# A change to a kernel

A Trainium2 kernel in raw Bass. Each change is traced through the code before it is run; then its result is given, and at the end why.

## The inputs

From the reference program:

~~~python
D_MODEL = 2048
BATCH = 1
SEQ = 256
DEPTH = 1
CHUNK = 64
N_MIXERS = 2
N_RWKV = (DEPTH + N_MIXERS - 1) // N_MIXERS
N_MAMBA = DEPTH // N_MIXERS
RWKV_HEAD = 64
RWKV_HEADS = D_MODEL // RWKV_HEAD
LORA_DECAY = 96
LORA_ICLR = 96
LORA_VALUE = 64
LORA_GATE = 256
GN_EPS = 64e-5
SSM_INNER = 2 * D_MODEL
SSM_HEAD = 64
SSM_HEADS = SSM_INNER // SSM_HEAD
SSM_GROUPS = 8
SSM_HPG = SSM_HEADS // SSM_GROUPS
SSM_STATE = 128
SSM_CONV = 4
SSM_BC = SSM_GROUPS * SSM_STATE
SSM_CONV_DIM = SSM_INNER + 2 * SSM_BC
SSM_PROJ = SSM_INNER + SSM_CONV_DIM + SSM_HEADS
FFN_HIDDEN = 5504
FFN_CONV = 3
RMS_EPS = 1e-6
N_MOD = 6
PLE_DIM = 256
ATTN_WIDTH = D_MODEL // 2
CONV_WIDTH = D_MODEL - ATTN_WIDTH
HEAD_DIM = 64
N_Q_HEADS = ATTN_WIDTH // HEAD_DIM
N_KV_HEADS = 4
GQA_GROUP = N_Q_HEADS // N_KV_HEADS
KV_WIDTH = N_KV_HEADS * HEAD_DIM
WINDOW = 128
BLOCK = 128
ROT_DIM = HEAD_DIM // 4
ROPE_THETA = 500000.0
CONV_K = 3
CONV_GROUPS = 16
EPS = 1e-6
NEG_INF = -1e30
def setup_inputs(seed=0):
    out = dict(first_inputs(seed))
    for name, value in second_inputs(seed + 1).items():
        if name != "x":
            out[name + "_2"] = value
    return out
def setup_inputs(seed=0):
    import zlib
    import numpy as np
    out = dict(_drawn_inputs(seed))
    spreads = {}
    factors = {'rwkv_w1': 4.282,
     'rwkv_w2': 4.278,
     'rwkv_a0': 3.441,
     'rwkv_ln_b': 8.0,
     'ffn_conv_b': 8.0,
     'norm_gain_2': 4.23,
     'q_norm_gain_2': 200.0,
     'k_norm_gain_2': 200.0,
     'attn_sinks_2': 64.0,
     'ple_gate_norm_gain_2': 198.5,
     'b_ple_gate_2': 200.0,
     'ple_norm_gain_2': 200.0,
     'w_ple_gate_2': 2.954}
    for name, (base, spread) in spreads.items():
        noise = np.random.default_rng([zlib.crc32(name.encode()), seed]).standard_normal(out[name].shape)
        drawn = base * np.exp(spread * noise) if base else spread * noise
        out[name] = jnp.asarray(drawn.astype(out[name].dtype))
    for name, factor in factors.items():
        out[name] = (out[name] * factor).astype(out[name].dtype)
    return out
~~~

## The kernel

This version passes the check below. Parts that the changes do not touch are left out, as marked.

~~~python
from contextlib import ExitStack
import numpy as np
import concourse.bass as bass
from concourse import mybir
F32 = mybir.dt.float32
F32R = mybir.dt.float32r
ACT = mybir.ActivationFunctionType
ALU = mybir.AluOpType
AX_X = mybir.AxisListType.X
D = 2048
S = 256
P = 128
NT = D // P
TT = S // P
CH = 64
NCH = S // CH
HD = 64
# ... lines 18 to 22 left out
BANKS = 4
KO = 12
E05 = float(np.exp(-0.5))
RMS_EPS, GN_EPS, NEG = 1e-6, 64e-5, -1e30
ROT, THETA, WINDOW = 16, 500000.0, 128
QH, KVH = 16, 4
PHASES = [("w1", 0, 1, 1, 0), ("a1", 0, 1, 1, 0), ("g1", 0, 2, 2, 0), ("k", NT - KO, NT - KO, NT - KO, 0),
          ("w2", 1, NT, NT, 0), ("a2", 1, NT, NT, 0), ("r", NT, NT, NT, 0), ("v", NT, NT, NT, 0), ("ada", 42, 0, 0, 0),
          ("g2", 2, NT, NT, 0),
          ("wo", NT, NT, 2 * NT, 1), ("fi", 2 * FT, 2 * FT, 4 * FT, 1), ("fo", 3 * NT, NT, 6 * NT, 1),
          ("pp", 2, 0, 0, 0), ("zk", 12, 12, 24, 1), ("zg", 8, 8, 16, 1), ("zc", 32, 32, 64, 1),
          ("zo", NT, NT, 2 * NT, 1), ("pg", NT, NT, 2 * NT, 1)]
UNITS = {p[0]: p[1] for p in PHASES}
UNIT, TILE, STEP, HALF, PART = {}, {}, {}, {}, {}
HALF_STEPS = []
_u = _t = _s = _h = _p = 0
for _name, _nu, _nt, _ns, _split in PHASES:
    UNIT[_name], TILE[_name], STEP[_name], HALF[_name], PART[_name] = _u, _t, _s, _h, _p
    _p += _nt * _split
    HALF_STEPS += [_s + _k + 1 for _k in range(2 * _nu * _split)]
    _u, _t, _s, _h = _u + _nu, _t + _nt, _s + _ns, _h + 2 * _nu * _split
# ... lines 44 to 52 stand in the diff
PARAM_COLS = [("ada_b", 96), ("ada_t", 96), ("n_mix_pre", NT), ("n_mix_post", NT), ("n_ffn_pre", NT),
              ("n_ffn_post", NT), ("mu", 6 * NT), ("w0", NT), ("a0", NT), ("k_k", NT), ("k_a", NT),
# ... lines 55 to 61 stand in the diff
    for name, w in cols:
        at[name] = (n, n + w)
        n += w
    return at, n
PCOL, NPARAM = columns(PARAM_COLS)
CCOL, NCONST = columns(CONST_COLS)
EARLY = CCOL["cos"][0]
ROW = KO * P + 2 * LORA + 2 * P
def constants():
    c = np.zeros((P, NCONST), np.float32)
    put = lambda name, a: c.__setitem__((slice(0, a.shape[0]), slice(*CCOL[name])), a)
    i, j = np.arange(P)[:, None], np.arange(P)[None, :]
    put("ident", (i == j).astype(np.float32))
# ... lines 75 to 80 stand in the diff
    put("eps", np.broadcast_to(np.array([RMS_EPS, GN_EPS], np.float32), (P, 2)))
    half = ROT // 2
    inv = np.power(np.float32(THETA), -np.arange(half, dtype=np.float32) * np.float32(2.0) / np.float32(ROT))
    ang = np.arange(S, dtype=np.float32)[None, :] * inv.astype(np.float32)[:, None]
    cos, sin, perm = np.ones((HD, S), np.float32), np.zeros((HD, S), np.float32), np.zeros((P, P), np.float32)
    cos[:half] = cos[half:ROT] = np.cos(ang)
    sin[:half] = sin[half:ROT] = np.sin(ang)
# ... lines 88 to 91 left out
    put("cos", np.concatenate([cos, cos]))
    put("sin", np.concatenate([sin, sin]))
    put("perm", perm)
    diag, prev = np.where(i >= j, 0.0, NEG), np.where(i + P - j < WINDOW, 0.0, NEG)
    put("amask", np.concatenate([diag, prev, diag], axis=1).astype(np.float32))
# ... lines 97 to 99 left out
        self.eng, self.sem, self.n, self.it, self.per = eng, sem, 0, None, 0
    def add(self, ins):
        self.n += 1
        ins.then_inc(self.sem, 1)
# ... lines 104 to 106 left out
    def sync(self):
        self.eng.wait_ge(self.sem, self.n if self.it is None else self.it * self.per + self.n)
# ... lines 109 to 115 left out
def build(nc, t, out, stage=99, dbg=None):
    with ExitStack() as ctx:
        def sb(name, shape):
            return ctx.enter_context(nc.sbuf_tensor(name, shape, F32))
        def sem(name):
            return ctx.enter_context(nc.semaphore(name))
        def param(name, i=None, n=1):
            a, b = PCOL[name]
            return prm[:, a:b] if i is None else prm[:, a + i:a + i + n]
        def param_at(name, off, i):
            return prm[:, bass.ds(PCOL[name][0] + off + i, 1)]
        def const(name):
            return cst[:, slice(*CCOL[name])]
        ring = sb("ring", [P, RING, 2048])
        prm = sb("prm", [P, NPARAM])
        cst = sb("cst", [P, NCONST])
        mod = sb("mod", [P, 96])
        omu = sb("omu", [P, 6 * NT])
        sc1 = sb("sc1", [P, NT])
# ... lines 135 to 146 stand in the diff
        pend = sb("pend", [P, NT, NCH])
        tmp = sb("tmp", [P, 1024])
        base = nc.sbuf_base
        def place(name, kib, shape, dt=F32):
# ... lines 151 to 153 left out
        bk_t = place("bk", 32, [P, 8192])
# ... lines 155 to 164 left out
        prob = place("prob", 64, [P, QH, 3 * P])
# ... lines 166 to 180 left out
        ps = ctx.enter_context(nc.psum_tensor("ps", [P, 8, 512], F32))
# ... lines 182 to 189 left out
        ld_ada = [[sem(f"ld_ada{q}_{j}") for j in range(6 - 4 * q)] for q in range(2)]
# ... lines 191 to 234 left out
        ar_rdy = sem("ar_rdy")
        c_g, e_g = sem("c_g"), sem("e_g")
        c_v, e_v = sem("c_v"), sem("e_v")
        c_bk, e_bk = sem("c_bk"), sem("e_bk")
        c_tt, e_tt = sem("c_tt"), sem("e_tt")
        c_r, e_r = sem("c_r"), sem("e_r")
        c_u, e_u = sem("c_u"), sem("e_u")
# ... lines 242 to 249 stand in the diff
        gn_b = sem("gn_b")
        gn_y = sem("gn_y")
        gn_add = sem("gn_add")
# ... lines 253 to 266 left out
        e_mm = sem("e_mm")
# ... lines 268 to 270 left out
        e_ev = sem("e_ev")
# ... lines 272 to 289 left out
        bk = bk_f.rearrange("p (i c a t) -> p i c a t", i=NT, c=NCH, a=2)
# ... lines 291 to 310 left out
        tt2 = flat_h.rearrange("p (n t) -> p n t", t=CH)
        flat_b = mixb[:].rearrange("p i s -> p (i s)")
        flat_c = cum[:].rearrange("p i s -> p (i s)")
# ... lines 314 to 320 stand in the diff
        pair = zb[:, 0:4096].rearrange("p (t s) -> p t s", s=CH)
        pair_2 = zb[:].rearrange("p (b m) -> p b m", b=2)
        st = tmp[:].rearrange("p (i v) -> p i v", v=HD)
        gab = flat_b.rearrange("p (n t) -> p n t", t=CH // 2)
        gab5 = gab.rearrange("p (e c i) t -> p e c i t", e=2, c=NCH)
        uv_e = uv.rearrange("p (i e v) -> p i e v", e=2, v=HD)
        gs4 = gs.rearrange("p (i e) t -> p i e t", e=2)
        def split64(a):
            return a.rearrange("p (c t) -> p c t", t=CH)
        def bk_tile(i, a):
            return bkv[:, bass.ds(i * NCH, NCH), a, :]
        def ar_tile(i, a):
            return split64(ar_n[:, bass.ds(i * 2 + a, 1), :].rearrange("p o s -> p (o s)"))
        def by_four(a):
            return a.rearrange("p (i c) t -> p i c t", c=NCH)
# ... lines 336 to 350 left out
        def _(sp):
            sp.dma_start(mixa[:].rearrange("p i s -> p (i s)"), t["x"]).then_inc(ld_x, 16)
            sp.dma_start(cst[:, 0:EARLY], t["const"][:, 0:EARLY]).then_inc(ld_cst, 16)
            sp.dma_start(cb[:], t["c"]).then_inc(ld_c, 16)
            sp.dma_start(prm[:], t["param"]).then_inc(ld_par, 16)
            def ada_pair(i):
                for j in range(2):
# ... lines 358 to 360 left out
                    sp.dma_start(ada_slot(0, s), t["ada"][i + NT * (1 - j)]).then_inc(ld_ada[0][s], 16)
# ... lines 362 to 370 left out
            sp.dma_start(cst[:, EARLY:], t["const"][:, EARLY:]).then_inc(ld_late, 16)
# ... lines 372 to 447 left out
        def _(pool):
            def ada(part):
# ... lines 450 to 466 left out
            pool.sem_inc(ar_rdy, 1)
            for q in range(4):
                pool.wait_ge(rexp, q + 1)
                r4 = ar_four(q, 1)
                nc.gpsimd.tensor_tensor(r4, r4, by_four(px[:, :, 1:CH + 1]), ALU.mult).then_inc(ar_rdy, 1)
# ... lines 472 to 481 left out
            for j in range(NT):
# ... lines 483 to 491 left out
                pool.dma_start(ada_w(j % 4), t["ada"][80 + j]).then_inc(ld_adw[j % 4], 16)
# ... lines 493 to 532 left out
        def _(pe):
            mm = nc.tensor.matmul
            ident = const("ident")
            def rms(k, sq, summed=0):
                ones = const("ones").to_broadcast([P, P])
                if summed:
                    pe.wait_ge(sq_acc, summed)
                    mm(ps[:, 7, 0:S], ones, sq_sum[:], start=True, stop=True).then_inc(rms_sum, 1)
# ... lines 541 to 549 left out
            def bank_free(tile, it=None, per=BANKS):
                if tile >= BANKS:
                    pe.wait_ge(tile_free, tile + 1 - BANKS if it is None else it * per + (tile + 1 - BANKS))
# ... lines 553 to 557 left out
            def project(name, act, k):
# ... lines 559 to 561 left out
                k_tiles(ring[:, u % RING], act, (TILE[name] + k) % BANKS).then_inc(pe_step, 1)
# ... lines 563 to 575 left out
            def project_split(name, x2, n, between=None, x_rdy=(), first_half=None):
                def one(k, it):
                    bank_free(TILE[name] + k, it)
                    for x in range(2):
# ... lines 580 to 582 left out
                        split_tiles(slot, 8, x2, 8 * x, (TILE[name] + k) % BANKS, x == 0, x == 1).then_inc(pe_step, 1)
# ... lines 584 to 594 left out
            def lora_out(name, width, kt, act, per_unit):
                for k in range(NT):
# ... lines 597 to 602 left out
                    for q in range(kt):
                        m = mm(ps[:, (TILE[name] + k) % BANKS, 0:S], w[:, q, o:o + P], act[q],
                               start=q == 0, stop=q == kt - 1)
                    m.then_inc(pe_step, 1)
            def head_spread(val, i, bank, col):
                for tt in range(TT):
                    m = spread_pair(val, tt * NH + 2 * i, bank, col + tt * P)
                return m
            def spread_pair(val, at_col, bank, col):
                for e in range(2):
# ... lines 613 to 618 stand in the diff
                    o = (c // 2) * NH + 2 * i
                    m = mm(ps[b:b + CH, bank, o:o + 2], src(i), const("blk2"), start=True, stop=True)
                return m
            def all_sums_by_head(src, bank):
                for tt in range(TT):
                    for i in range(NT):
                        m = mm(ps[:, bank, tt * NH + 2 * i:tt * NH + 2 * i + 2], src(i)[:, tt * P:(tt + 1) * P], const("blk2"),
                               start=True, stop=True)
                return m
# ... lines 628 to 630 left out
            for i in range(NT):
                pe.wait_ge(mix_b, 4 * (i + 1))
                pe.wait_ge(ld_row[i % RING], 16 * (i // RING + 1))
                for n, (name, o, m) in enumerate(hidden):
                    last = mm(ps[0:m, n // 2, (n % 2) * S:(n % 2 + 1) * S], ring[:, i % RING, o:o + m], mix_slot(name, i),
# ... lines 636 to 638 left out
                for m in range(KO):
                    last = mm(outer_bank(m), ring[:, i % RING, m * P:(m + 1) * P], mixb[:, i, :],
                              start=i == 0 and m % 2 == 0, stop=i == NT - 1, skip_group_check=True)
                last.then_inc(s1_step, 1)
            for k in range(NT - KO):
# ... lines 644 to 648 left out
                k_tiles(ring[:, (UNIT["k"] + k) % RING], mixb, (TILE["k"] + k) % BANKS).then_inc(pe_step, 1)
# ... lines 650 to 657 left out
            all_sums_by_head(lambda i: ar_i[:, i, 1, :], 4).then_inc(hs_sum, 1)
# ... lines 659 to 706 left out
            def t1_natural():
                pe.wait_ge(zero_rdy, 1)
                for b in range(4):
                    pe.wait_ge(e_tt, b + 5)
                    for s in range(8 * b, 8 * b + 8):
                        for o in (0, CH):
                            m = mm(ps[o:o + CH, 4 + b, s % 8 * CH:(s % 8 + 1) * CH], pair[o:o + CH, :, s],
                                   ident[o:o + CH, o:o + CH], start=True, stop=True)
                    m.then_inc(c_tt, 1)
            def a21_t1():
                pe.wait_ge(e_tt, 12)
                for n in range(2 * CH // 2):
                    for o in (0, CH):
                        m = mm(ps[o:o + CH, 4 + n // 16, n % 16 * HC:(n % 16 + 1) * HC], tt2[o:o + CH, n, :],
# ... lines 721 to 723 left out
            def t2_a21_t1():
                pe.wait_ge(e_tt, 16)
                for n in range(2 * CH // 2):
                    for o in (0, CH):
                        m = mm(ps[o:o + HC, 4 + n // 16, n % 16 * HC:(n % 16 + 1) * HC], xzp[o:o + CH, n, :],
                               tt2[o:o + CH, n, HC:CH], start=True, stop=True)
                    if n % 16 == 15:
# ... lines 731 to 742 stand in the diff
                elif k == 10:
                    t1_natural()
                elif k == 11:
                    a21_t1()
                elif k == 12:
                    t2_a21_t1()
            pe.wait_ge(ar_rdy, 5)
            pe.wait_ge(tile_free, TILE["g2"])
            pe.wait_ge(e_tt, 20)
            def grams(c, lo, hi):
                for g in range(lo, hi, 2):
                    if c:
                        pe.wait_ge(*((e_r, c), (e_u, 2 * c), (e_s, c), (e_y, c))[g // 2])
                    for n in range(4):
                        i = 2 * g + n
                        for e in range(2):
                            b = HD * e
                            m = mm(ps[:, GRAM_BANK[g + e], n * P:(n + 1) * P], bk[b:b + HD, i, c, :, :],
# ... lines 761 to 764 left out
            for c in range(NCH):
# ... lines 766 to 772 left out
                for i in range(NT):
# ... lines 774 to 777 left out
                    if i % 8 == 7:
                        m.then_inc(c_bk, 1)
# ... lines 780 to 802 left out
                for hh in range(NH):
                    i, b = hh // 2, HD * (hh % 2)
                    m = mm(at_head(hh, 4), tt2[b:b + CH, c * NT + i, :], rr[b:b + CH, i, :], start=True, stop=True)
                m.then_inc(c_u, 1)
                if c < NCH - 1:
# ... lines 808 to 812 left out
                if c < NCH - 1:
                    for hh in range(NH):
                        i, b = hh // 2, HD * (hh % 2)
                        m = mm(at_head(hh, 2), bkt[:, i, b:b + HD], uv[:, hh * HD:(hh + 1) * HD], start=True, stop=True)
                    m.then_inc(c_s, 1)
                for hh in range(NH):
                    m = mm(at_head(hh, 6), uv[:, hh * HD:(hh + 1) * HD], gs[:, hh, CH:P], start=c == 0 and hh % 16 < 2,
                           stop=True, skip_group_check=True)
                m.then_inc(c_y, 1)
                if c < NCH - 1:
                    grams(c + 1, 2, 8)
            def bonus(q):
# ... lines 825 to 831 stand in the diff
                if k % 8 == 0:
                    unit_in(u)
                bank_free(TILE["g2"] + k)
                w = ring[:, u % RING].rearrange("p (q m) -> p q m", q=2)
                for kk in range(2):
# ... lines 837 to 842 stand in the diff
            sums_by_head(NCH - 1, lambda i: y_sq[NCH - 1][:, i, :], 2).then_inc(hs_sum, 1)
            gate_tile(0)
            gate_tile(1)
            pe.wait_ge(hs_root, 2)
            pe.wait_ge(hs_rec, 2)
            for q in range(8):
                if q >= 2:
                    pe.wait_ge(gn_y, q - 1)
                for e in range(2):
                    m = head_spread(rs, 2 * q + e, 6 + q % 2, e * S)
                m.then_inc(gn_bc, 1)
                if q < 6:
                    bonus(q + 2)
                if q < 7:
                    gate_tile(2 * q + 2)
# ... lines 858 to 864 stand in the diff
                    bank_free(TILE["fo"] + k, it)
                    for x in range(6):
                        if k == 0:
                            pe.wait_ge(hid_rdy, min(FT, 8 * x + 8) + 2)
                        slot = half_in("fo", 6 * k + x, it, 3)
                        split_tiles(slot, min(8, FT - 8 * x), tiles_of(hid_pair), 8 * x,
                                    (TILE["fo"] + k) % BANKS, x == 0, x == 5).then_inc(pe_step, 1)
            rms(3, None, 2 * NT)
            x2 = tiles_of(x_pair)
            def head_sums(e):
                for tt in range(TT):
                    m = mm(ps[:, 4, tt * 32 + 2 * e:tt * 32 + 2 * e + 2], qsq[:, e, tt * P:tt * P + P],
                           const("blk2"), start=True, stop=True)
# ... lines 878 to 891 left out
            def after_zk(k):
                if k == 0:
                    p_pair(7)
                elif k == 1:
                    pe.wait_ge(zsq_sum, 3)
                    for i in range(4):
                        m = mm(ps[:, 7, 0:S], const("ones").to_broadcast([P, P]), zsq[:, 0, i * S:(i + 1) * S],
# ... lines 899 to 902 left out
                for e in new_heads(k):
                    if e == 1:
                        pe.wait_ge(rms_root, 5)
                    pe.wait_ge(tile_free, TILE["zk"] + e + 1)
# ... lines 907 to 911 left out
                    if e >= 2:
                        pe.wait_ge(at["rot"], e - 1)
                    mm(ps[:, 6 + e % 2, 0:S], const("perm"), qk[:, e, :], start=True, stop=True).then_inc(at["qk"], 1)
# ... lines 915 to 920 stand in the diff
            project_split("zk", x2, 12, after_zk, ((x_lo, 6), (x_lo, 8)), two_pairs)
            def scores(n):
                i, b = n // 2, HD * (n % 2)
# ... lines 924 to 928 left out
                bank = 4 + n % 4
                mm(ps[:, bank, 0:P], qk[b:b + HD, 2 + i, 0:P], qk[b:b + HD, kt, 0:P], start=True, stop=True)
                mm(ps[:, bank, P:3 * P], qk[b:b + HD, 2 + i, P:S], qk[b:b + HD, kt, :],
                   start=True, stop=True).then_inc(at["sc"], 1)
            def after_zg(k):
                if k == 0:
                    pe.wait_ge(tile_free, TILE["zk"] + 12)
                    for tt in range(TT):
                        for i in range(2):
                            m = nc.tensor.transpose(ps[:, 5, (2 * tt + i) * P:(2 * tt + i + 1) * P],
                                                    vfm[:, i, tt * P:(tt + 1) * P], ident)
# ... lines 940 to 953 left out
            def pv(n):
# ... lines 955 to 963 left out
                mm(o[:, P:S], vtok[:, 1, kv:kv + HD], p[:, 2 * P:3 * P], start=False, stop=True).then_inc(at["pv"], 1)
# ... lines 965 to 980 left out
            def after_zo(k):
                if k == 9:
                    pe.wait_ge(e_acc, NT)
                    mm(ps[:, 7, 0:S], const("ones").to_broadcast([P, P]), esum, start=True, stop=True).then_inc(rms_sum, 1)
# ... lines 985 to 990 left out
        def _(act):
# ... lines 992 to 994 left out
            def bank(t):
# ... lines 996 to 1001 left out
            def root(k):
# ... lines 1003 to 1005 left out
                A(rms_rt, ps[:, 7, 0:S], ACT.Sqrt, scale=1.0 / D, bias=const("eps")[:, 0:1]).then_inc(rms_root, 1)
            def mix(name):
                m = MIX[name]
                with act.Fori(0, NT // 4) as it:
                    for k in range(4):
                        i = it * 4 + k
                        A(at_tile(MIX_BUF[name], i), at_tile(h, i), ACT.Identity,
                          scale=omu[:, bass.ds(i + m * NT, 1)]).then_inc(mix_a, 1)
            phase = {p[0]: p for p in PHASES}
            def hi_part(name, j, it=None, rounds=1):
# ... lines 1016 to 1019 left out
                for x in range(2):
# ... lines 1021 to 1025 left out
                    A(whi[:, hf % WB, 0:m], ring[:, u % RING, 1024 * x:1024 * x + m], ACT.Copy).then_inc(w_hi, 1)
            def part_out(name, k, it=None):
# ... lines 1028 to 1030 left out
                A(part[:, (TILE[name] + k) % 4, :], ps[:, (TILE[name] + k) % BANKS, S:2 * S], ACT.Copy).then_inc(x_part, 1)
# ... lines 1032 to 1061 left out
            def evac(name, n, ops):
                _, nu, nt, ns, split = phase[name]
                s0, t0, q, per = STEP[name], TILE[name], ns // nt, nu // nt
                def one(k, it, last=False):
                    act.wait_ge(pe_step, s0 + q * (k + 1) if it is None else it * (4 * q) + (s0 + q * (k + 1)))
                    ops(k if it is None else it * 4 + k, bank(t0 + k)).then_inc(tile_free, 1)
# ... lines 1068 to 1083 left out
            for i in range(NT):
# ... lines 1085 to 1090 left out
                for name in "wagk":
                    A(mix_slot(name, i), h[:, i, :], ACT.Identity,
                      scale=omu[:, MIX[name] * NT + i:MIX[name] * NT + i + 1]).then_inc(mix_a, 1)
# ... lines 1094 to 1097 left out
            act.sem_inc(tile_free, 2)
# ... lines 1099 to 1120 left out
            def r_tile(k, it=None):
                act.wait_ge(pe_step, STEP["r"] + k + 1 if it is None else it * 4 + (STEP["r"] + k + 1))
                i = k if it is None else it * 4 + k
                A(ar_tile(i, 1), split64(bank(TILE["r"] + k)), ACT.Copy).then_inc(tile_free, 1)
            for q in range(4):
# ... lines 1126 to 1129 left out
                A(pxq[:, :, 1:CH + 1], split64(c4), ACT.Exp, scale=-E05)
                A(tmq[:, 0:1024], c4, ACT.Exp, scale=E05).then_inc(pw_rdy, 1)
                act.wait_ge(pw_rdy, q + 1)
                A(pend[:, 4 * q:4 * q + 4, :].rearrange("p i c -> p (i c)"), pxq[:, :, CH], ACT.Copy)
# ... lines 1134 to 1136 left out
            for half in range(2):
                for g in range(4):
                    act.wait_ge(gab_tr, 4 * half + g + 1)
                    A(pair[:, 32 * half + 8 * g:32 * half + 8 * g + 8, :].rearrange("p t s -> p (t s)"),
                      ps[:, 4 + g, :], ACT.Copy).then_inc(pair_rdy, 1)
# ... lines 1142 to 1145 left out
            for q in range(4):
                act.wait_ge(ar_rdy, q + 1)
                A(px[:, :, 1:CH + 1], split64(flat_c[:, 1024 * q:1024 * (q + 1)]), ACT.Exp, scale=-E05).then_inc(rexp, 1)
            act.wait_ge(ar_rdy, 5)
            HC = CH // 2
# ... lines 1151 to 1159 stand in the diff
                    if k < 10:
                        r0 = 32 * (k - 8) + 8 * b
                        A(tt2.rearrange("p n t -> p t n")[:, r0:r0 + 8, :], ps[:, 4 + b, :].rearrange("p (t n) -> p t n", t=8),
                          ACT.Copy).then_inc(e_tt, 1)
# ... lines 1164 to 1166 left out
                    for o in (0, CH):
                        if k == 10:
                            m = A(t1p.rearrange("p n s -> p s n")[o:o + HC, 8 * b:8 * b + 8, :],
                                  ps[o:o + HC, 4 + b, :].rearrange("p (s n) -> p s n", s=8), ACT.Copy)
                        elif k == 11:
                            m = A(xzp[o + HC:o + CH, n16, :], ps[o + HC:o + CH, 4 + b, :].rearrange("p (n s) -> p n s", s=HC),
                                  ACT.Copy)
                        else:
                            m = A(tt2[o:o + HC, n16, HC:CH], ps[o:o + HC, 4 + b, :].rearrange("p (n s) -> p n s", s=HC),
                                  ACT.Copy)
                    m.then_inc(e_tt, 1)
            for c in range(NCH):
                for x in range(2):
                    act.wait_ge(c_v, 2 * c + x + 1)
                    A(uv[CH:P, 1024 * x:1024 * (x + 1)], ps[0:CH, 2 * x:2 * x + 2, :].rearrange("p b n -> p (b n)"),
                      ACT.Copy).then_inc(e_v, 1)
                for x in range(2):
                    act.wait_ge(c_bk, 2 * c + x + 1)
                    A(bkt[:, 8 * x:8 * x + 8, :].rearrange("p i m -> p (i m)"),
                      ps[:, 4 + 2 * x:6 + 2 * x, :].rearrange("p b n -> p (b n)"), ACT.Copy).then_inc(e_bk, 1)
                act.wait_ge(c_r, 2 * c + 1)
                A(rr.rearrange("p i v -> p (i v)"), ps[:, 0:2, :].rearrange("p b n -> p (b n)"), ACT.Copy).then_inc(e_r, 1)
                act.wait_ge(c_u, c + 1)
                A(uv_e[0:CH, :, 1, :], ps[CH:P, 4:6, :].rearrange("p b n -> p (b n)").rearrange("p (i v) -> p i v", v=HD),
                  ACT.Copy).then_inc(e_u, 1)
# ... lines 1192 to 1194 left out
                A(ar[:, :, c, 0, :], y_new, ACT.Copy).then_inc(e_y, 1)
            act.wait_ge(hs_sum, 2)
            A(rt[:], ps[:, 2, 0:64], ACT.Sqrt, scale=1.0 / HD, bias=const("eps")[:, 1:2]).then_inc(hs_root, 1)
            def y_hi_part(n):
                act.wait_ge(tile_free, TILE["g2"] + 4 * n + 4)
                A(yhi[:, 4 * n:4 * n + 4, :], yc[:, 4 * n:4 * n + 4, :], ACT.Copy).then_inc(y_hi, 1)
            for q in range(8):
                act.wait_ge(gn_v, q + 1)
# ... lines 1203 to 1209 stand in the diff
            y_hi_part(3)
            def raw_and_square(dst, sq=mixb, gates=None):
                def ops(i, b):
                    if gates is None:
                        A(at_tile(dst, i), b, ACT.Copy)
# ... lines 1215 to 1268 left out
            def p_out(k):
                act.wait_ge(e_mm, k + 1)
                A(ee_0[:, 2 * k:2 * k + 2, :].rearrange("p i s -> p (i s)"), ps[:, 4 + k % 3, :], ACT.Copy).then_inc(e_ev, 1)
            def scaled_hi(i, gain):
                A(xhi[:, i, :], xr[:, i, :], ACT.Identity, scale=param(gain, i)).then_inc(x_hi, 1)
# ... lines 1274 to 1284 left out
            def k_ops(i):
                b = join_in("zk", i)
                if i >= 10:
                    A(vfm[:, i - 10, :], b, ACT.Copy).then_inc(tile_free, 1)
# ... lines 1289 to 1291 left out
            for k in range(12):
# ... lines 1293 to 1304 left out
                if k == 11:
                    act.wait_ge(at["sum"], 1)
                    A(rt[:].rearrange("p (a n) -> p a n", a=2)[:, :, 0:20],
                      ps[:, 4, 0:64].rearrange("p (a n) -> p a n", a=2)[:, :, 0:20], ACT.Sqrt, scale=1.0 / HD,
                      bias=const("eps")[:, 0:1]).then_inc(at["root"], 1)
                part_out("zk", k)
            for k in range(8):
# ... lines 1312 to 1317 left out
                if k == 1:
                    act.wait_ge(v_tr, 1)
                    A(vtok[:].rearrange("p a s -> p (a s)"), ps[:, 5, :], ACT.Copy).then_inc(v_cp, 1)
                part_out("zg", k)
            def exps(n):
                row = prob[:, n, :]
                A(row[:, 0:P], row[:, 0:P], ACT.Exp, bias=nmax[:, n:n + 1], accum_out=den[:, n:n + 1])
# ... lines 1325 to 1331 stand in the diff
                A(tmp[:, 3 * S:4 * S], join_in("zc", 4 * i + 3), ACT.Tanh, scale=0.5).then_inc(cv_silu, 1)
            def conv_hi(i):
                act.wait_ge(cz, i + 1)
                if i == 0:
                    act.wait_ge(at["sc"], QH)
                A(cvhi[:, i, :], tmp[:, 0:S], ACT.Copy).then_inc(cv_hi, 1)
            for k in range(32):
# ... lines 1339 to 1342 left out
                elif k % 4 == 0:
                    conv_end(i - 1)
                elif k % 4 == 1 and i:
                    conv_hi(i - 1)
                elif k % 4 == 2:
                    act.wait_ge(at["cp"], i + 1)
                    A(tmp[:, S:2 * S], tmp[:, 2 * S:3 * S], ACT.Identity, scale=param("cw", 16 + i)).then_inc(cv_act, 1)
                if k == 6:
                    act.wait_ge(at["max"], 1)
                if 6 <= k < 6 + QH:
                    exps(k - 6)
                n = k - 13
                if 0 <= n < QH:
# ... lines 1356 to 1358 left out
                    A(ptr[:, n % 2, :], ps[:, 4 + n % 2, 0:3 * P], ACT.Copy).then_inc(at["tre"], 1)
# ... lines 1360 to 1382 left out
            def gate(k):
                if k >= 4:
                    act.wait_ge(x_done, 2 * NT + k - 3)
                A(tmp[:, (k % 4) * S:(k % 4 + 1) * S], join_in("pg", k), ACT.Sigmoid,
                  bias=param("b_gate", k)).then_inc(tile_free, 1)
# ... lines 1388 to 1400 left out
        def _(dve):
# ... lines 1402 to 1417 left out
            def lo_part(name, j, it=None, rounds=1):
                u = UNIT[name] + j
                n = 2048 if name != "fo" or j % 3 < 2 else (FT - 32) * P
                for x in range(2):
# ... lines 1422 to 1424 left out
                    V.tensor_tensor(wlo[:, hf % WB, 0:m], ring[:, u % RING, 1024 * x:1024 * x + m],
                                    whi[:, hf % WB, 0:m].bitcast(F32), ALU.subtract).then_inc(w_lo, 1)
            def join(name, k, it=None):
# ... lines 1428 to 1430 left out
                return V.tensor_tensor(o, ps[:, (TILE[name] + k) % BANKS, 0:S], o, ALU.add).then_inc(joined, 1)
# ... lines 1432 to 1447 left out
            def split_x(src, hi, lo, ready, base, sem_done, pieces=range(4)):
                for q in pieces:
                    dve.wait_ge(ready, base + 4 * (q + 1))
                    own(V.tensor_copy(hi[:, 4 * q:4 * q + 4, :], src[:, 4 * q:4 * q + 4, :]))
                    V.tensor_tensor(lo[:, 4 * q:4 * q + 4, :], src[:, 4 * q:4 * q + 4, :],
                                    hi[:, 4 * q:4 * q + 4, :].bitcast(F32), ALU.subtract).then_inc(sem_done, 1)
# ... lines 1454 to 1522 left out
            for i in range(NT):
# ... lines 1524 to 1527 left out
                V.tensor_tensor(ar_tile(i, 1), ar_tile(i, 0), ar_tile(i, 0), ALU.mult).then_inc(k_sq, 1)
            with dve.Fori(0, NT // 4) as it:
                for k in range(4):
                    dve.wait_ge(tile_free, it * 4 + (TILE["w2"] + k + 1))
                    c_i = at_tile(cum, it * 4 + k)
                    V.tensor_tensor_scan(c_i, const("smask"), c_i, 0.0, ALU.mult, ALU.add).then_inc(cum_rdy, 1)
# ... lines 1534 to 1567 left out
            def ada_ring(j):
                u = RV_UNIT["ada", j]
# ... lines 1570 to 1575 left out
            for r in range(1, HC):
# ... lines 1577 to 1579 left out
                for (lo, hi, _), o in zip(cuts, rooms):
                    own.add(V.tensor_tensor(o, ta[:, :, lo:r, lo:hi].rearrange("p b s j -> p b j s"),
                                            ta[:, :, r, lo:r].unsqueeze(2).to_broadcast([P, 2, hi - lo, r - lo]),
                                            ALU.mult))
                own.sync()
                for (lo, hi, _), o in zip(cuts, rooms):
# ... lines 1586 to 1597 stand in the diff
                for g in range(8):
                    dve.wait_ge(c_g, 8 * c + g + 1)
                    if c and g == 0:
                        dve.wait_ge(c_y, c)
                    V.tensor_tensor(gs4[:, g // 2 * 4:g // 2 * 4 + 4, g % 2, :],
                                    ps[:, GRAM_BANK[g], :].rearrange("p (n t) -> p n t", t=P),
# ... lines 1604 to 1609 stand in the diff
                if c == NCH - 1:
                    break
                dve.wait_ge(c_s, c + 1)
                s_new = ps[:, 2:4, :].rearrange("p b n -> p (b n)").rearrange("p (i v) -> p i v", v=HD)
# ... lines 1614 to 1619 left out
            own.add(V.tensor_tensor(res_gate[:, 0:NT], mod[:, 2 * NT:3 * NT], param("n_mix_post"), ALU.mult))
            own.sync()
            dve.sem_inc(gates_rdy, 1)
# ... lines 1623 to 1633 left out
            def gated_y(q):
                dve.wait_ge(gn_add, q + 1)
                for i in range(2 * q, 2 * q + 2):
                    dve.wait_ge(pe_step, STEP["g2"] + i + 1)
                    V.tensor_tensor(yc[:, i, :], yc[:, i, :], ps[:, (TILE["g2"] + i) % BANKS, 0:S], ALU.mult).then_inc(tile_free, 1)
            def y_lo_part(n):
                dve.wait_ge(y_hi, n + 1)
                V.tensor_tensor(ylo[:, 4 * n:4 * n + 4, :], yc[:, 4 * n:4 * n + 4, :],
                                yhi[:, 4 * n:4 * n + 4, :].bitcast(F32), ALU.subtract).then_inc(y_lo, 1)
# ... lines 1643 to 1663 left out
            dve.sem_inc(gates_rdy, 1)
# ... lines 1665 to 1667 left out
            V.scalar_tensor_tensor(sc1[:], mod[:, 4 * NT:5 * NT], 1.0, param("n_ffn_pre"), ALU.add, ALU.mult).then_inc(mod_rdy, 1)
# ... lines 1669 to 1678 left out
            def gated(j, it, k0):
# ... lines 1680 to 1685 left out
                V.tensor_tensor(at_tile(hidlo, j), g, hi.bitcast(F32), ALU.subtract).then_inc(hid_rdy, 1)
# ... lines 1687 to 1705 left out
            dve.sem_inc(hid_rdy, 2)
# ... lines 1707 to 1725 left out
            for k in range(12):
# ... lines 1727 to 1739 left out
                for e in new_heads(k):
                    dve.wait_ge(at["qk"], e + 1)
                    own.add(V.tensor_tensor(tmp[:, (e % 2) * S:(e % 2 + 1) * S], ps[:, 6 + e % 2, 0:S], const("sin"), ALU.mult))
                    own(V.tensor_tensor(qk[:, e, :], qk[:, e, :], const("cos"), ALU.mult))
                    V.tensor_tensor(qk[:, e, :], qk[:, e, :], tmp[:, (e % 2) * S:(e % 2 + 1) * S], ALU.add).then_inc(at["rot"], 1)
            def masked(n):
                dve.wait_ge(at["sc"], n + 1)
                for a, b, o in ((0, P, n), (P, 3 * P, QH + n)):
                    m = V.tensor_tensor_reduce(out=prob[:, n, a:b], in0=ps[:, 4 + n % 4, a:b], in1=const("amask")[:, a:b],
                                               scale=HD ** -0.5, scalar=3 * NEG, op0=ALU.add, op1=ALU.max,
                                               accum_out=nmax[:, o:o + 1])
# ... lines 1751 to 1760 left out
                    masked(2 * (k - 6) + 1)
            def maxima():
                sink2 = param("sink").unsqueeze(1).to_broadcast([P, 2, QH])
# ... lines 1764 to 1778 stand in the diff
                                            den[:, n].unsqueeze(2).to_broadcast([P, 4, P]), ALU.mult))
                else:
                    d = den[:, QH + 4 * g:QH + 4 * g + 4]
# ... lines 1782 to 1787 left out
            def conv_mid(i):
                dve.wait_ge(cv_act, 2 * FT + i + 1)
                own(V.scalar_tensor_tensor(yv[:, 1:S], u[:, 0:S - 1], param("cw", 8 + i), yv[:, 1:S], ALU.mult, ALU.add))
                own(V.scalar_tensor_tensor(yv[:, 2:S], u[:, 0:S - 2], param("cw", i), yv[:, 2:S], ALU.mult, ALU.add))
# ... lines 1792 to 1797 left out
            def conv_lo(i):
                dve.wait_ge(cv_hi, i + 1)
                V.tensor_tensor(cvlo[:, i, :], tmp[:, 0:S], cvhi[:, i, :].bitcast(F32), ALU.subtract).then_inc(at["cc"], 1)
            for k in range(32):
# ... lines 1802 to 1813 left out
                if k >= 15 and k % 2 == 1 and k < 31:
# ... lines 1815 to 1819 left out
                    V.tensor_tensor(avlo[:, n, :], o, avhi[:, n, :].bitcast(F32), ALU.subtract).then_inc(at["gs"], 1)
                join_scaled("zc", k)
                if k % 4 == 1:
# ... lines 1823 to 1825 left out
                    dve.sem_inc(tile_free, 2)
# ... lines 1827 to 1850 left out
            def gate(k):
                dve.wait_ge(tile_free, TILE["pg"] + k + 1)
                g = tmp[:, (k % 4) * S:(k % 4 + 1) * S]
                V.scalar_tensor_tensor(g, ee[:, k, :], param("n_ple", k), g, ALU.mult, ALU.mult).then_inc(gate_e, 1)
# ... lines 1855 to 1875 left out
def lay_out(a):
# ... lines 1877 to 1893 left out
    par = {
# ... lines 1895 to 1901 left out
        "kg": np.tile(f["k_norm_gain_2"][0], 2)[:, None],
        "sink": np.tile(f["attn_sinks_2"][0][heads][None, :], (P, 1)), "cw": vec(f["conv_w_2"][0].reshape(-1)),
# ... lines 1904 to 1940 left out
~~~

## The check

Each version is built for the chip and then run in the instruction-level simulator with its race detector on. The run must end, and the outputs must be finite and agree with the reference within bounds. A version can fail by a data race, a semaphore race, a deadlock, NaN or inf, wrong values, a read of memory that it has not written, or a refusal by the build. The simulator fills memory that was never written with NaN and refuses most reads of bytes that still belong to an earlier tile. The race detector takes semaphore waits and drains, with what follows from them, as order. Queue order serves between TensorE's matmuls and transposes, except in the row-tile case below; on another engine it does not order a compute instruction's write after an earlier compute instruction's read, whatever the distance. It also counts as data races, when nothing orders them, two engines on one PSUM bank and 32-partition quadrant, reads included; two matmuls from different row tiles of one tiling mode into one bank and quadrant; and two Pool instructions in which different Q7 cores both read or both write the same 16 partitions, the cores being counted from each operand's start partition. A wait on an engine's compute instruction covers its earlier compute instructions. Most reads of SBUF or PSUM bytes last written under another tensor's name are refused, padding included.

## Change 1, to the kernel above

~~~diff
--- before.py
+++ after.py
@@ -44,9 +44,9 @@
 WB = 4
 RV = [("r", k) for k in range(NT)]
 for _k in range(NT):
-    RV += [("v", _k)] + [("ada", len(RV) - NT - _k + _j) for _j in range(0 if _k < 5 else 1 if _k < 8 else 3 if _k == 8 else 2)]
+    RV += [("v", _k)] + [("ada", len(RV) - NT - _k + _j) for _j in range(0 if _k < 4 else 1 if _k == 4 else 3 if _k == 8 else 2)]
 RING_DOTS = len(RV) - 2 * NT
-SCAN_DOTS = (6, 6, 6, 4)
+SCAN_DOTS = (4, 6, 6, 2)
 RV += [("ada", RING_DOTS + _k) for _k in range(sum(SCAN_DOTS))]
 RV_UNIT = {x: UNIT["r"] + j for j, x in enumerate(RV)}
 assert len(RV) == 74 and len(RV_UNIT) == 74
@@ -55,7 +55,7 @@
               ("r_k", NT), ("ln_w", NT), ("ln_b", NT), ("fcw", 3 * 2 * FT), ("fcb", 2 * FT),
               ("n2", NT), ("qg", 1), ("kg", 1), ("sink", QH), ("cw", 3 * 8), ("n_gate", NT),
               ("b_gate", NT), ("n_ple", NT)]
-CONST_COLS = [("ident", P), ("gmask", P), ("smask", S), ("blk2", 2), ("cen", P), ("ones", 1),
+CONST_COLS = [("ident", P), ("gmask", P), ("smask", S), ("blk2", 2), ("blk", P), ("cen", P), ("ones", 1),
               ("eps", 2), ("cos", S), ("sin", S), ("perm", P), ("amask", 3 * P)]
 def columns(cols):
     at, n = {}, 0
@@ -75,6 +75,7 @@
     s, t = i % CH, j % CH
     put("gmask", np.where(j < CH, s < t, s <= t).astype(np.float32))
     put("smask", np.broadcast_to((np.arange(S) % CH != 0).astype(np.float32), (P, S)))
+    put("blk", (i // HD == j // HD).astype(np.float32))
     put("blk2", (i // HD == np.arange(2)[None, :]).astype(np.float32))
     put("cen", (i == j) - (i // HD == j // HD).astype(np.float32) / np.float32(HD))
     put("ones", np.ones((P, 1), np.float32))
@@ -135,12 +136,9 @@
         res_gate = sb("res_gate", [P, 2 * NT])
         sums = sb("sums", [P, 12])
         oka = sb("oka", [P, NT])
-        nmax = sb("nmax", [P, 2 * QH])
-        den = sb("den", [P, 2 * QH])
-        esink = sb("esink", [P, 2 * QH])
+        nmax, den, esink = (omu[:, 2 * QH * k:2 * QH * (k + 1)] for k in range(3))
         rt = sb("rt", [P, 64])
         rs = sb("rs", [P, 64])
-        bon = sb("bon", [P, 64])
         sg = sb("sg", [P, 2, S])
         sq_sum = sb("sq_sum", [P, S])
         px = sb("px", [P, 4 * NCH, CH + 1])
@@ -242,8 +240,6 @@
         c_y, e_y = sem("c_y"), sem("e_y")
         c_s, e_s = sem("c_s"), sem("e_s")
         bonp = sem("bonp")
-        bon_sum = sem("bon_sum")
-        bon_cp = sem("bon_cp")
         bon_bc = sem("bon_bc")
         gn_bc = sem("gn_bc")
         gn_v = sem("gn_v")
@@ -314,7 +310,6 @@
         rr = flat_c[:, 0:1024].rearrange("p (i v) -> p i v", v=HD)
         t1p, xzp = (flat_c[:, 2048 * k:2048 * (k + 1)].rearrange("p (n s) -> p n s", s=CH // 2) for k in range(2))
         uv = flat_c[:, 2048:4096]
-        rkr = h
         tmp_2, px_2 = zb[:, 0:1024], zb[:, 1024:1024 + 4 * NCH * (CH + 1)].rearrange("p (n t) -> p n t", t=CH + 1)
         y_sq = [a.rearrange("p (i t) -> p i t", t=CH) for a in (zb[:, 2048:3072], zb[:, 3072:4096], flat_c[:, 1024:2048],
                                                                 flat_b[:, 0:1024])]
@@ -613,6 +608,9 @@
                     m = mm(ps[e * HD:(e + 1) * HD, bank, col:col + P],
                            val[:, at_col + e:at_col + e + 1].to_broadcast([P, HD]), ident, start=True, stop=True)
                 return m
+            def keep_clock(n):
+                for _ in range(n):
+                    mm(ps[:, 6, 0:S], ident, const("smask"), start=True, stop=True)
             def sums_by_head(c, src, bank):
                 b = CH * (c % 2)
                 for i in range(NT):
@@ -731,12 +729,8 @@
                         m.then_inc(c_tt, 1)
             for k in range(NT):
                 project("v", mixb, k)
-                if k == 6:
-                    pe.wait_ge(bonp, 1)
-                    all_sums_by_head(lambda i: rkr[:, i, :], 4).then_inc(bon_sum, 1)
-                elif k == 8:
+                if k == 8:
                     pe.wait_ge(base_rdy, 1)
-                    pe.wait_ge(bon_cp, 1)
                     turned(0)
                 elif k == 9:
                     turned(1)
@@ -825,7 +819,7 @@
                 if q >= 2:
                     pe.wait_ge(gn_v, q - 1)
                 for e in range(2):
-                    m = head_spread(bon, 2 * q + e, 4 + q % 2, e * S)
+                    m = mm(ps[:, 4 + q % 2, e * S:(e + 1) * S], const("blk"), bk[:, 2 * q + e, :, 1, :], start=True, stop=True)
                 m.then_inc(bon_bc, 1)
             def gate_tile(k):
                 u = UNIT["g2"] + k // 8
@@ -837,6 +831,7 @@
                     m = mm(ps[:, (TILE["g2"] + k) % BANKS, 0:S], w[:, kk, (k % 8) * P:(k % 8 + 1) * P],
                            sg[:, kk, :], start=kk == 0, stop=kk == 1)
                 m.then_inc(pe_step, 1)
+            pe.wait_ge(bonp, 1)
             bonus(0)
             bonus(1)
             pe.wait_ge(e_y, NCH)
@@ -858,7 +853,9 @@
                     gate_tile(2 * q + 3)
             project_split("wo", tiles_of(y_pair), NT, x_rdy=((y_lo, 2), (y_lo, 4)))
             rms(1, None, NT)
+            keep_clock(10)
             rms(2, mixb)
+            keep_clock(18)
             project_split("fi", tiles_of(x_pair), 2 * FT, x_rdy=((x_lo, 2), (x_lo, 4)))
             with pe.Fori(0, NT // 4) as it:
                 for k in range(4):
@@ -915,6 +912,7 @@
             pe.wait_ge(ld_p, 16)
             for k in range(5):
                 p_pair(k)
+            keep_clock(8)
             def two_pairs():
                 p_pair(5)
                 p_pair(6)
@@ -1151,9 +1149,6 @@
             for k in range(NT):
                 act.wait_ge(pe_step, STEP["v"] + k + 1)
                 A(mixa[:, k, :], bank(TILE["v"] + k), ACT.Copy).then_inc(tile_free, 1)
-                if k == 6:
-                    act.wait_ge(bon_sum, 1)
-                    A(bon[:], ps[:, 4, 0:64], ACT.Copy).then_inc(bon_cp, 1)
                 for b in range(4 if 8 <= k <= 12 else 0):
                     act.wait_ge(c_tt, 4 * (k - 8) + b + 1)
                     n16 = slice(16 * b, 16 * b + 16)
@@ -1203,7 +1198,7 @@
                 for i in range(2 * q, 2 * q + 2):
                     m = A(mixa[:, i, :], mixa[:, i, :], ACT.Identity, bias=param("ln_b", i))
                 m.then_inc(gn_b, 1)
-                if q == 0:
+                if q == 2:
                     hi_part("wo", 0)
                 if q in (3, 5, 7):
                     y_hi_part((q - 3) // 2)
@@ -1325,7 +1320,7 @@
                 A(row[:, P:3 * P], row[:, P:3 * P], ACT.Exp, bias=nmax[:, QH + n:QH + n + 1],
                       accum_out=den[:, QH + n:QH + n + 1])
                 if n % 4 == 3:
-                    s = esink[:].rearrange("p (a n) -> p a n", a=2)[:, :, n - 3:n + 1]
+                    s = esink.rearrange("p (a n) -> p a n", a=2)[:, :, n - 3:n + 1]
                     A(s, s, ACT.Exp).then_inc(at["es"], 1)
             t0 = TILE["zc"]
             def conv_end(i):
@@ -1586,12 +1581,6 @@
                     own.add(V.tensor_reduce(ta[:, :, r, lo:hi], o, AX_X, ALU.add))
                 own.sync()
             dve.sem_inc(base_rdy, 1)
-            dve.wait_ge(ar_rdy, 5)
-            for i in range(NT):
-                own.add(V.scalar_tensor_tensor(split64(rkr[:, i, :]), bk_tile(i, 1), param("r_k", i), ar_tile(i, 1),
-                                               ALU.mult, ALU.mult))
-            own.sync()
-            dve.sem_inc(bonp, 1)
             for j in range(RING_DOTS):
                 ada_ring(j)
             for c in range(NCH):
@@ -1604,6 +1593,13 @@
                                     const("gmask").unsqueeze(1).to_broadcast([P, 4, P]), ALU.mult).then_inc(e_g, 1)
                 for j in range(SCAN_DOTS[c]):
                     ada_ring(RING_DOTS + sum(SCAN_DOTS[:c]) + j)
+                if c == NCH - 1:
+                    dve.wait_ge(c_bk, 2 * NCH)
+                    for i in range(NT):
+                        own.add(V.scalar_tensor_tensor(bk_tile(i, 1), bk_tile(i, 1), param("r_k", i), ar_tile(i, 1),
+                                                       ALU.mult, ALU.mult))
+                    own.sync()
+                    dve.sem_inc(bonp, 1)
                 dve.wait_ge(c_u, c + 1)
                 V.tensor_copy(uv_e[0:CH, :, 0, :], ps[0:CH, 4:6, :].rearrange("p b n -> p (b n)")
                               .rearrange("p (i v) -> p i v", v=HD)).then_inc(e_u, 1)
@@ -1764,15 +1760,15 @@
                 two = lambda a: a.rearrange("p (a n) -> p a n", a=2)
                 own.sync()
                 dve.wait_ge(at["sce"], QH)
-                own(V.tensor_tensor(two(nmax[:]), two(nmax[:]), sink2, ALU.max))
-                own.add(V.tensor_tensor(two(esink[:]), sink2, two(nmax[:]), ALU.subtract))
-                own(V.tensor_scalar(nmax[:], nmax[:], -1.0, None, ALU.mult))
+                own(V.tensor_tensor(two(nmax), two(nmax), sink2, ALU.max))
+                own.add(V.tensor_tensor(two(esink), sink2, two(nmax), ALU.subtract))
+                own(V.tensor_scalar(nmax, nmax, -1.0, None, ALU.mult))
                 dve.sem_inc(at["max"], 1)
             def weights(g, block):
                 n = slice(4 * g, 4 * g + 4)
                 if block == 0:
                     dve.wait_ge(at["es"], g + 1)
-                    d, s = (a[:].rearrange("p (a n) -> p a n", a=2)[:, :, n] for a in (den, esink))
+                    d, s = (a.rearrange("p (a n) -> p a n", a=2)[:, :, n] for a in (den, esink))
                     own(V.tensor_tensor(d, d, s, ALU.add))
                     own(V.reciprocal(d, d))
                     own.add(V.tensor_tensor(prob[:, n, 0:P], prob[:, n, 0:P],
~~~

### Trace

1. The diff in order.
- `RV`, `SCAN_DOTS`: placement of the ada units in the ring.
- `CONST_COLS` and `put("blk", ...)`: a new 128-column constant.
- `nmax, den, esink` become slices of `omu`; `bon` goes.
- `bon_sum`, `bon_cp` and `rkr` go.
- `keep_clock(n)`: matmuls into bank 6, columns 0 to 255.
- PE v loop: the k == 6 block and the `bon_cp` wait go.
- `bonus`: reads `blk` and `bk[:, 2q+e, :, 1, :]`, writes bank 4 + q % 2; a `bonp` wait precedes it.
- `keep_clock(10)`, `(18)`, `(8)`: three call sites.
- ACT: the `bon` copy goes; `hi_part("wo", 0)` moves from q == 0 to q == 2; `esink` loses its `[:]`.
- DVE: the product moves from `rkr` before the scan to in place in `bk`, at c == 3; `nmax`, `den`, `esink` spellings.

2. Ring counts. Old: k = 5..7 give 3, k = 8 gives 3, k = 9..15 give 14, so 20; 20 + 22 = 42. New: k = 4 gives 1, k = 5..7 give 6, k = 8 gives 3, k = 9..15 give 14, so 24; 4+6+6+2 = 18; the sum is 42 and 32 + 42 = 74, so the assert holds. Could PE starve in v while DVE is still before `ada_ring(0)`? DVE reaches it after `base_rdy`. Its printed input chain is `gab_tr`, `pair_rdy`, both ahead of ACT's v loop, and PE's own wait on `base_rdy` sits at k == 8. No printed edge runs from base back to a v unit. The loads' slot waits are left out.

3. Constants and space. `blk` is `(i // HD == j // HD)`, [128,1] against [1,128], so [128,128]. It precedes `cos`, so the `EARLY` load brings it in. Added bytes per partition: 512. Removed: 3 × 128 + 256 = 640. The total shrinks by 128.

4. `omu` slices. `omu` is [P, 96]; the slices are 0:32, 32:64, 64:96. Does an ACT `mix` read of `omu` still run when `masked(0)` writes `nmax`? The mixes feed k, r and v. `masked(0)` waits `at["sc"]` 1, from a PE score matmul long after PE waited on ACT results of those phases, such as `e_y`; ACT increments `e_y` after its mixes in program order, and a wait on a compute instruction covers earlier compute instructions of the engine. Both tensors carry the name `omu`, so no foreign-name read arises. The slices are access patterns, so `esink.rearrange` and `den[:, n]` stay well formed.

5. The product at c == 3. DVE waits `c_bk` 8; each chunk gives two (`i % 8 == 7`), and ACT waits the same 7 and 8. All 32 `c_g` were waited on too, so PE's gram and transpose reads of `bk` are done before the in-place write. Was the removed `dve.wait_ge(ar_rdy, 5)` needed? PE waits `ar_rdy` 5 before its grams, and DVE waits `c_g`, so the order follows through PE. ACT's `ar[:, :, c, 0, :]` write touches a = 0 only, and the product reads a = 1. `own.sync()` precedes `sem_inc(bonp, 1)`, so completion is covered. PE's wait on `bonp` comes after its `c_u` and `c_y`; DVE raises `bonp` before it waits `c_u` 4, needing only `c_bk`, which PE issues earlier. No cycle.

6. The new bonus operand. `bk[:, 2q+e, :, 1, :]` is [128, 4, 64], 256 moving columns into 256 output columns, half a bank for each e. The Trainium skill allows up to 512 fp32 in one bank. `blk` sums within each 64-row head and broadcasts it to all 64 rows, which matches the former `blk2` sum followed by `spread_pair`. The values agree.

7. `hi_part("wo", 0)` at q == 2. ACT has waited `gn_v` 3 there. Could DVE's `lo_part` wait on `w_hi` before it signals `gn_v` 3? The lines that place `lo_part`, and the address of `whi` against `bk`, are left out; nothing printed faults it.

8. `keep_clock(10)` and `(18)`. They write bank 6. The last earlier use is `head_spread` at q = 6. Is its read over? `project_split("wo", ...)` waits `y_lo` 4; `y_lo` follows `yhi`, the `gated_y` tiles and `gn_add`, all downstream of the `gn_y` evacuations. The wo and fi projections use banks 0 to 3 (`% BANKS`) and `rms` uses bank 7. Closed.

9. `keep_clock(8)`, after `for k in range(5): p_pair(k)`. ACT's evacuation is

`A(ee_0[:, 2 * k:2 * k + 2, :]..., ps[:, 4 + k % 3, :], ACT.Copy).then_inc(e_ev, 1)`

with `act.wait_ge(e_mm, k + 1)`. So pairs 0, 1, 2, 3, 4 lie in banks 4, 5, 6, 4, 5. Pair 2 is in bank 6, all 512 columns. `keep_clock` writes `ps[:, 6, 0:S]`, half of that pair. Has PE waited for `p_out(2)`, that is `e_ev` 3, by then? Reuse of bank 4 by pair 3 needs `e_ev` 1, and reuse of bank 5 by pair 4 needs `e_ev` 2. Bank 6 is next reused by pair 5, and `p_pair(5)` is in `two_pairs()`, after `keep_clock(8)`. `keep_clock` itself contains only the `mm` loop, with no wait.

10. Does anything else order it? `p_pair`'s body is left out, but rotation over three banks demands only `e_ev` k − 2, giving 2 at k = 4. The copy of pair 2 waits `e_mm` 3, which orders it after pair 2's matmuls but not before later PE writes. The visible `pe.wait_ge(ld_p, 16)` concerns a load. So PE's write of bank 6 and ACT's read of it on all four quadrants stand unordered. The Trainium skill's PSUM page says two engines on one bank and quadrant at the same time are a collision, which the hardware does not arbitrate. If the matmul lands first, pair 2's first tile is replaced by the mask besides.

11. Weighing. The moved product, the `omu` overlay and the ring recount close on counted waits. The `hi_part` shift rests on unseen lines. The third `keep_clock` call overwrites a bank whose reader PE has not waited for, and a detector that goes by order flags it on any schedule. The forecast is a data race on PSUM bank 6 between `keep_clock(8)` and `p_out(2)`; wrong values could only come after it.

Verdict before the run: it fails with a data race (chance of passing: 7 in 100).

### Result

The version failed with a data race.

~~~text
PsumBankConflict: PSUM bank conflict (core 0): Activation READ(ps) and the earlier PE WRITE(ps) both use PSUM bank 6, partitions 0-31, and nothing orders them: the earlier instruction is PE instruction #7428 and engine Activation is only synchronized with PE instructions through #7418.
Prior Instruction I-5112 :  PE Matmult out=[dt.float32@ps_set+3072:[[4096, 128], [1, 256]]] in=[dt.float32@cst_set+256:[[1797, 128], [1, 256]], dt.float32@cst_set:[[1797, 128], [1, 128]]] start_tensor_calc=True stop_tensor_calc=True tile_size=(128, 128) tile_position=(0, 0) 
Current Instruction I-9930 : ACT Activation wait:S[e_mm]>=3 out=[dt.float32@ee_0_77_set+1024:[[4096, 128], [1, 512]]] in=[dt.float32@ps_set+3072:[[4096, 128], [1, 512]], 0, 1, 0] func=ActivationFunctionType.Copy  update:S[e_ev]++1
~~~

## Trying a fix

Steps 9 and 10 found it. PE #7428 is a `keep_clock(8)` matmul into bank 6; Activation's `p_out(2)`, waiting `e_mm` 3, is synchronized only through PE #7418. PE needs `e_ev` 3 before the filler; waiting there keeps its bank and its place before `zk`.

~~~diff
--- before.py
+++ after.py
@@ -913,4 +913,5 @@
             for k in range(5):
                 p_pair(k)
+            pe.wait_ge(e_ev, 3)
             keep_clock(8)
             def two_pairs():
~~~

The third `e_ev` increment belongs to `p_out(2)`, so all eight filler writes follow its read of bank 6, and later increments follow that counted one on the same engine. The new risk is a deadlock, if left-out ACT code puts `p_out(2)` behind a `zk` step; that is unlikely, since `p_pair(5)` likely needs the same count early in `zk`. A later hidden fault in the `omu` overlay remains possible. Chance of passing: 86 in 100.

The patched version passed the check.

The pass confirms the missing order: with `pe.wait_ge(e_ev, 3)` in front, all eight fillers follow the copy of pair 2, and no deadlock came, though where `p_out(2)` stands and what `p_pair(5)` waits on were guesses at left-out lines. The patch cures the fault. It gives up the overlap with that copy of this filler; the other two `keep_clock` calls needed no mending. The patched version was not run on a chip.

## Why change 1 failed

The deciding rule, from the check's text and the Trainium skill's page "PSUM — Partial Sum Buffer", is that two engines on one bank and quadrant need an order between them, and the chip does not supply it. Before the change, nothing printed wrote bank 6 between pair 2 and `p_pair(5)`.

A run on a chip could be harmed: the page records collisions with wrong reads and error 1004.

The trace in hindsight. The forecast was right, and by the true cause. Steps 9 and 10 decided it.

`p_pair`'s body is left out, so the `e_ev` values 1 and 2 in those steps were inferred; the message confirms the missing order. Step 7 left `hi_part` open on unprinted lines, and step 2 left the slot waits open. The patched version keeps the `hi_part` move and the whole ring placement, 24 ring units and 18 in the scan, so the check accepts both. Steps 3 and 5, with 512 bytes added against 640 removed and `c_bk` at 8, hold on a recount. Step 4 says that the mixes feed k, r and v; the printed loop over `"wagk"` reads `omu` for w, a and g as well. Its conclusion stands, since ACT makes those reads before `e_y` too.

To carry over. When filler matmuls are added to keep the PE busy, check at each call site which other engine may still read or write the target PSUM bank, and find the wait, direct or through another engine, that orders that access against the filler; one bank may be free at two sites and occupied at a third.
